# A change to a kernel

A Trainium2 kernel in Tile for eight cores. Each change is traced through the code before it is run; then its result is given, and at the end why.

## The inputs

From the reference program:

~~~python
D_MODEL = 1024
BATCH = 1
SEQ = 512
DEPTH = 1
CHUNK = 64
MEM_LEN = 256
NORM_EPS = 1e-6
GN_EPS = 1e-5
LRU_W = 512
LRU_BLOCKS = 8
LRU_BW = LRU_W // LRU_BLOCKS
CONV_W = 4
LRU_C = 8.0
CA_HEADS = 8
CA_HD = 64
CA_PREV = 8
CA_BAND = (CA_PREV + 1) * CHUNK
REL_CLIP = 128
RET_HEADS = 8
RET_HD = 64
RET_VD = 64
DIFF_HEADS = 4
DIFF_HD = 64
DIFF_VD = 2 * DIFF_HD
Q_BLOCK = 128
MX_HEADS = 4
MX_HD = 128
N_GROUPS = 4
EXP_PER_GROUP = 8
N_EXPERTS = N_GROUPS * EXP_PER_GROUP
TOP_K = 2
D_EXPERT = 512
MOE_BLOCK = 256
N_BRANCH = 4
BRANCH_W = 512
SPLIT_WIDTHS = (
    LRU_W, LRU_W,
    CA_HEADS * CA_HD, CA_HEADS * CA_HD, CA_HEADS * CA_HD,
    RET_HEADS * RET_HD, RET_HEADS * RET_HD, RET_HEADS * RET_VD, RET_HEADS * RET_VD,
    DIFF_HEADS * 2 * DIFF_HD, DIFF_HEADS * 2 * DIFF_HD, DIFF_HEADS * DIFF_VD,
    N_BRANCH * D_MODEL,
)
IN_COLS = sum(SPLIT_WIDTHS)
kernel_name = "hybrid_lru_chunkattn_retention_diffattn_hmoe"
~~~

The reference program's inputs, by name, type and shape, before any split over the cores:

~~~text
x: bfloat16 [1, 512, 1024]
mem: bfloat16 [1, 256, 1024]
norm_mix: bfloat16 [1, 1024]
w_in: bfloat16 [1, 1024, 10240]
conv_w: bfloat16 [1, 4, 512]
conv_b: bfloat16 [1, 512]
lru_wa: bfloat16 [1, 8, 64, 64]
lru_ba: bfloat16 [1, 512]
lru_wx: bfloat16 [1, 8, 64, 64]
lru_bx: bfloat16 [1, 512]
lru_lambda: bfloat16 [1, 512]
ca_rel_bias: bfloat16 [1, 8, 257]
diff_lambda: bfloat16 [1, 4, 64]
diff_subln: bfloat16 [1, 128]
w_branch: bfloat16 [1, 4, 512, 1024]
w_out: bfloat16 [1, 1024, 1024]
norm_mem: bfloat16 [1, 1024]
mem_norm: bfloat16 [1024]
w_mq: bfloat16 [1, 1024, 512]
w_mk: bfloat16 [1, 1024, 512]
w_mv: bfloat16 [1, 1024, 512]
w_mo: bfloat16 [1, 512, 1024]
norm_ffn: bfloat16 [1, 1024]
w_group: bfloat16 [1, 1024, 4]
b_group: bfloat16 [1, 4]
w_router: bfloat16 [1, 1024, 32]
b_router: bfloat16 [1, 32]
w1: bfloat16 [1, 32, 1024, 512]
w3: bfloat16 [1, 32, 1024, 512]
w2: bfloat16 [1, 32, 512, 1024]
final_norm: bfloat16 [1024]
~~~

## The kernel

This version passes the check below. Parts that the changes do not touch are left out, as marked.

~~~python
import numpy as np
import ml_dtypes
import concourse.bass as bass
from concourse import mybir
BF = mybir.dt.bfloat16
FH = mybir.dt.float16
F32 = mybir.dt.float32
U32 = mybir.dt.uint32
ALU = mybir.AluOpType
ACT = mybir.ActivationFunctionType
AX = mybir.AxisListType
ALLC = ("core_a", "core_b", "hbm")
GROUPS = [list(range(8))]
NEG = -1.0e30
CAP = 72
LOW = min(CAP, 64)
PAIR = 128
NXB = -(-(512 - LOW) // LOW)
def input_shard_spec():
    return {
        "conv_w": (None, None, ALLC),
        "conv_b": (None, ALLC),
        "lru_wa": (None, ALLC, None, None),
        "lru_ba": (None, ALLC),
        "lru_wx": (None, ALLC, None, None),
        "lru_bx": (None, ALLC),
        "lru_lambda": (None, ALLC),
        "ca_rel_bias": (None, ALLC, None),
        "mem": (None, "hbm", None),
        "w_mk": (None, None, ("core_a", "core_b")),
        "w_mv": (None, None, ("core_a", "core_b")),
        "w1": (None, ALLC, None, None),
        "w3": (None, ALLC, None, None),
        "w2": (None, ALLC, None, None),
    }
def _consts(nc):
    bf = ml_dtypes.bfloat16
    idn = np.eye(128, dtype=np.float32)
    q = np.arange(128)[:, None]
    u = np.arange(512)[None, :] - 384
    base = np.where(u <= q, u + 128, 2 * q - u + 128).astype(np.float32)
    base = np.where((u >= 64) & (q < 64), NEG, base)
    tri = np.kron(np.eye(2), np.triu(np.ones((64, 64)), 1))
    blk = np.kron(np.eye(2), np.ones((64, 64)))
    cb = np.concatenate([idn, idn[::-1], base, tri, blk, np.ones((128, 128))], axis=1).astype(bf)
    k = np.arange(128)[:, None]
    q2 = np.arange(512)[None, :]
    dec = np.where(q2 >= k, q2 - k, 1.0e6).astype(np.float32)
    slopes = 2.0 ** (-8.0 * np.arange(1, 5) / 4)
    logg = np.log(1.0 - 2.0 ** (-5.0 - np.arange(8)))
    pc = np.zeros((8, 128, 2), np.float32)
    for c in range(8):
        pc[c, :, 0] = slopes[c // 2]
        pc[c, :, 1] = logg[c]
    return (nc.inline_tensor(cb, name="k_cb"), nc.inline_tensor(dec, name="k_dec"),
            nc.inline_tensor(pc, name="k_pc"))
def kernel(tc, ins, outs):
    nc = tc.nc
    cb_d, dec_d, pc_d = _consts(nc)
    V, S, G, PE = nc.vector, nc.scalar, nc.gpsimd, nc.tensor
    mm = PE.matmul
    def stt(out, in0, scalar, in1, op0, op1, **kw):
        return V.scalar_tensor_tensor(out, in0, scalar, in1, op0, op1, **kw)
    with tc.sbuf_pool(name="base", bufs=1) as base, \
         tc.sbuf_pool(name="arena", bufs=1) as ar, \
         tc.psum_pool(name="ps", bufs=6) as pp:
        def ps(shape, dt=F32):
            return pp.tile(shape, dt, tag="ps", bufs=6, name="ps")
        def warm(n):
            pw = ps([128, 512])
            for _ in range(n):
                mm(pw[:], wz[:, 0:128], wz[:])
        def T(shape, dt, name):
            return base.tile(shape, dt, name=name)
        KB = 1024
        class Region:
            def __init__(self, start, size):
                self.start, self.end, self.cur = start, start + size, start
            def __call__(self, shape, dt, name, bufs=1, tag=None):
                n = int(np.prod(shape[1:])) * mybir.dt.size(dt)
                n = (n + 31) // 32 * 32
                o = self.cur
                self.cur += n * bufs
                assert self.cur <= self.end, (name, self.cur, self.end)
                return ar.tile(shape, dt, name=name, tag=tag or name, bufs=bufs, offset=o)
        RB = Region(0, 64 * KB)
# ... lines 87 to 91 left out
        wmo = RB([128, 4, 1024], BF, "wmo")
        ew = [None] * 4
        mo = None
        def load_up(reg, e, a=None):
            a = a or reg([128, 8, 1024], BF, f"w13_{e}")
            c = reg([128, 4, 1024], BF, f"w2_{e}")
            nc.sync.dma_start(out=a[:, :, 0:512], in_=ins["w1"][0, e].rearrange("(k p) n -> p k n", p=128))
            nc.sync.dma_start(out=a[:, :, 512:1024], in_=ins["w3"][0, e].rearrange("(k p) n -> p k n", p=128))
            ew[e] = (a, c)
        def load_down(e, k0=0, k1=4):
            nc.sync.dma_start(out=ew[e][1][:, k0:k1], in_=ins["w2"][0, e, 128 * k0:128 * k1].rearrange("(k p) n -> p k n", p=128))
        def load_expert(reg, e, a=None):
            load_up(reg, e, a)
            load_down(e)
        cb = T([128, 1152], BF, "cb")
        ident, jrev, abase = cb[:, 0:128], cb[:, 128:256], cb[:, 256:768]
        tri, blk, ones = cb[:, 768:896], cb[:, 896:1024], cb[:, 1024:1152]
        identh = T([128, 128], FH, "identh")
        prow = T([48, 128], BF, "prow")
# ... lines 111 to 113 left out
        prm = T([128, 48], F32, "prm")
        pc = T([128, 2], F32, "pc")
        brt = T([128, 36], BF, "brt")
        wrt = T([128, 8, 36], BF, "wrt")
# ... lines 118 to 136 left out
        G_MEM, G_FFN, G_FIN = 0, 8, 16
        CB, CS = 64 * KB, 100 * KB
        if True:
            RX = Region(CB, 16 * KB)
            R1 = Region(CB + 16 * KB, CS - 16 * KB)
            RL = Region(CB, 16 * KB)
            Q = R1
            ET = mybir.EngineType
# ... lines 145 to 147 left out
            ms.__enter__()
            hi64 = slice(64, 128)
            xin = RX([128, 4, 1024], BF, "xin")
            for t in range(4):
# ... lines 152 to 156 left out
            lamc = Q([128, 1], BF, "lamc")
            nc.scalar.dma_start(out=cb[:, 0:128], in_=cb_d[:, 0:128])
            nc.scalar.dma_start(out=pmix[:], in_=ins["norm_mix"][0].rearrange("(a b) -> a b", a=8))
            nc.scalar.dma_start(out=lamc[hi64], in_=ins["lru_lambda"][0].unsqueeze(1))
            for i, nm in enumerate(("conv_b", "lru_ba", "lru_bx")):
                nc.sync.dma_start(out=prow[29 + i:30 + i, 64:128], in_=ins[nm][:, :])
            nc.sync.dma_start(out=prow[25:29, 64:128], in_=ins["conv_w"][0])
            nc.sync.dma_start(out=cb[:, 128:1152], in_=cb_d[:, 128:1152])
            pid = nc.sync.partition_id()
            V.memset(wz[:], 0.0)
# ... lines 167 to 192 left out
            G.dma_start(out=wlr[64:128, 1, 64:128], in_=ins["lru_wx"][0, 0])
            for i, nm in enumerate(("norm_mem", "norm_ffn")):
                G.dma_start(out=prow[8 * i:8 * i + 8, :], in_=ins[nm][0].rearrange("(a b) -> a b", a=8))
            G.dma_start(out=prow[16:24, :], in_=ins["final_norm"][:].rearrange("(a b) -> a b", a=8))
            G.dma_start(out=prow[24:25, :], in_=ins["diff_subln"][:, :])
            frd = nc.dram_tensor("frow_d", [640], BF)
            off = dict(ax=0, ag=512, bq=1024, bk=1536, bv=2048, cq=2560, ck=3072, cv=3584, cg=4096, dq=4608, dk=5120, dv=5632, g=6144)
            def wsl(start, n):
                return ins["w_in"][0, :, bass.ds(start, n)].rearrange("(k p) n -> p k n", p=128)
            brev = Q([128, 512], BF, "brev")
            w1t = Q([128, 8, 128], BF, "wi1")
# ... lines 204 to 208 left out
            def load2(wt, lo, hi):
                nc.sync.dma_start(out=wt[:, :, 0:64], in_=wsl(pid * 64 + off[lo], 64))
                nc.sync.dma_start(out=wt[:, :, 64:128], in_=wsl(pid * 64 + off[hi], 64))
            nc.sync.dma_start(out=pc[:], in_=pc_d[bass.ds(pid, 1)].rearrange("a p c -> (a p) c"))
            load2(w3t, "bq", "dq")
            load2(w4t, "bk", "dk")
# ... lines 215 to 220 left out
            def rstd_pow(out, ssum, n, eps):
                t = base.tile(list(ssum.shape), F32, tag="rsm", bufs=4, name="rsm")
                V.tensor_scalar(t[:], ssum, 1.0 / n, eps, ALU.mult, ALU.add)
                G.tensor_tensor(out, t[:], mh[0:ssum.shape[0], 0:ssum.shape[1]], ALU.pow)
# ... lines 225 to 227 left out
            for t in range(4):
                if t % 2 == 1:
                    S.activation(xn[:, t], xin[:, t], ACT.Square, accum_out=ssx[:, t:t + 1])
                else:
                    stt(xn[:, t], xin[:, t], 1.0, xin[:, t], ALU.mult, ALU.mult, accum_out=ssx[:, t:t + 1])
            V.tensor_copy(identh[:], ident)
            V.tensor_scalar(id2[:], ident, 2.0, None, ALU.mult)
            ptm = ps([128, 8], BF)
            PE.transpose(ptm[:], pmix[:], ident[0:8, 0:8])
            for h in range(2):
                rstd_pow(rx[:, 2 * h:2 * h + 2], ssx[:, 2 * h:2 * h + 2], 1024.0, 1e-6)
            V.tensor_copy(gmix[:], ptm[:])
            for t in range(4):
                V.tensor_scalar(xn[:, t], xin[:, t], rx[:, t:t + 1], None, ALU.mult)
            frow = Q([1, 640], BF, "frow")
            G.tensor_copy(frow[:, 0:384], rel[:, 256:257].to_broadcast([1, 384]))
            rev = bass.AP(tensor=rel[:].tensor, offset=rel[:, 256:257].offset, ap=[rel[:].ap[0], (-1, 257)])
            G.tensor_copy(frow[:, 383:640], rev)
            G.dma_start(out=frd[:].unsqueeze(0), in_=frow[:])
            mmem = Q([128, 8], BF, "mmem")
            G.dma_start(out=mmem[:], in_=ins["mem_norm"][:].rearrange("(p k) -> p k", k=8))
            G.dma_start(out=dlam[:].rearrange("p a b -> p (a b)"), in_=ins["diff_lambda"][0].flatten().partition_broadcast(128))
            G.dma_start(out=brt[:, 0:4], in_=ins["b_group"][0].partition_broadcast(128))
            G.dma_start(out=brt[:, 4:36], in_=ins["b_router"][0].partition_broadcast(128))
            G.dma_start(out=wrt[:, :, 0:4], in_=ins["w_group"][0].rearrange("(k p) n -> p k n", p=128))
            G.dma_start(out=wrt[:, :, 4:36], in_=ins["w_router"][0].rearrange("(k p) n -> p k n", p=128))
            nc.sync.dma_start(out=brev[:], in_=bass.AP(tensor=frd, offset=0, ap=[(1, 128), (1, 512)]))
            nc.sync.dma_start(out=wgt[:], in_=wsl(pid * 512 + off["g"], 512))
            dec = Q([128, 512], F32, "dec")
            nc.sync.dma_start(out=dec[:], in_=dec_d[:, :])
            memt = Q([128, 1024], BF, "memt")
            wmk = Q([128, 8, 128], BF, "wmk")
            wmv = Q([128, 8, 128], BF, "wmv")
            nc.sync.dma_start(out=memt[:], in_=ins["mem"][0])
            nc.sync.dma_start(out=wmk[:], in_=ins["w_mk"][0].rearrange("(p k) n -> p k n", k=8))
            nc.sync.dma_start(out=wmv[:], in_=ins["w_mv"][0].rearrange("(p k) n -> p k n", k=8))
            nc.sync.dma_start(out=xmy[:], in_=ins["x"][0, bass.ds(pid * 64, 64), :])
            wb = ins["w_branch"][0]
            nc.sync.dma_start(out=wab[0:64], in_=wb[1].rearrange("(r p) n -> p r n", p=64))
            nc.sync.dma_start(out=wab[64:128], in_=wb[0].rearrange("(r p) n -> p r n", p=64))
            nc.sync.dma_start(out=wc[:], in_=wb[2].rearrange("(r p) n -> p r n", p=128))
            nc.sync.dma_start(out=wd[:], in_=wb[3].rearrange("(r p) n -> p r n", p=128))
            for h in range(2):
                nc.sync.dma_start(out=wout[:, 4 * h:4 * h + 4], in_=ins["w_out"][0, 512 * h:512 * h + 512].rearrange("(k p) n -> p k n", p=128))
            nc.sync.dma_start(out=wmq[:, 0:4], in_=ins["w_mq"][0, 0:512].rearrange("(k p) n -> p k n", p=128))
            hT = Q([128, 8, 512], FH, "hT")
            pts = [ps([128, 2, 512], FH) for _ in range(4)]
            for t in range(4):
                for k in range(8):
                    PE.transpose(pts[k // 2][:, k % 2, 128 * t:128 * t + 128], xn[:, t, 128 * k:128 * k + 128], identh[:])
            for k in range(8):
                if k in (2, 3, 6):
                    S.activation(hT[:, k], pts[k // 2][:, k % 2], ACT.Copy, scale=gmix[:, k:k + 1])
                else:
                    V.tensor_scalar(hT[:, k], pts[k // 2][:, k % 2], gmix[:, k:k + 1], None, ALU.mult)
            def proj(wt):
                p = ps([128, 512])
                for k in range(8):
                    mm(p[:], wt[:, k], hT[:, k], start=(k == 0), stop=(k == 7))
                return p
            islope = Q([128, 128], BF, "islope")
            dcw = Q([128, 4, 128], FH, "dcw")
            vv = Q([128, 4, 256], FH, "vv")
            def s8(ap):
                return ap.rearrange("p (s c) -> p s c", s=8)
            p = proj(w3t)
            S.mul(bq[0:64], p[0:64], 0.125)
            V.tensor_scalar(dq[hi64], p[hi64], 0.125, None, ALU.mult)
            V.tensor_scalar(islope[:], ident, pc[:, 0:1], None, ALU.mult)
            p = proj(w4t)
            S.copy(bdk[:], p[:])
            def params():
                pt = ps([128, 48], BF)
                PE.transpose(pt[:], prow[:], ident[0:48, 0:48])
                V.tensor_copy(prm[:], pt[:])
                V.tensor_scalar(lr[hi64, 6:8], prm[hi64, 30:32], 0.5, None, ALU.mult)
                for j in range(4):
                    V.tensor_scalar(dcw[:, j], ident, prm[:, 25 + j:26 + j], None, ALU.mult)
                V.tensor_scalar(sub8[:], prm[:, 24:25], 0.8, None, ALU.mult)
            nsp = lr[hi64, 5:6]
            sp_ = Q([128, 8], F32, "sp_")
            def lc(i):
                return sp_[hi64, i:i + 1]
            def f_sp0():
                stt(lc(0), lamc[hi64], -1.0, lamc[hi64], ALU.mult, ALU.min)
                S.activation(lc(1), lc(0), ACT.Exp)
                V.tensor_scalar(lr[hi64, 3:4], lamc[hi64], -1.0, 0.0, ALU.mult, ALU.max)
            def f_sp1():
                V.tensor_scalar(lc(2), lc(1), 2.0, None, ALU.add)
                V.reciprocal(lc(3), lc(2))
                stt(lc(4), lc(1), 2.0, lc(3), ALU.mult, ALU.mult)
                S.activation(lc(5), lc(4), ACT.Exp)
                V.tensor_scalar(lc(6), lc(1), 1.0, None, ALU.add)
            def f_sp2():
                V.tensor_tensor(lc(2), lc(6), lc(5), ALU.add)
                V.tensor_tensor(lc(0), lc(6), lc(5), ALU.subtract)
                V.reciprocal(lc(3), lc(2))
                V.tensor_tensor(lc(0), lc(0), lc(3), ALU.mult)
                stt(lc(4), lc(0), 2.0, lc(4), ALU.mult, ALU.add)
            def f_sp3():
                V.tensor_tensor(lr[hi64, 4:5], lc(4), lr[hi64, 3:4], ALU.add)
                V.tensor_scalar(nsp, lr[hi64, 4:5], -4.0, None, ALU.mult)
            def f_p1():
                p = proj(w1t)
                S.copy(xr[hi64, 3:515], p[hi64])
                V.tensor_copy(cq[0:64], p[0:64])
            cgt = Q([128, 4, 64], F32, "cgt")
            cgs = Q([128, 4, 64], F32, "cgs")
            def f_v(t):
                p = ps([128, 320])
                for k in range(8):
                    mm(p[:], hT[:, k, 128 * t:128 * t + 128], wvt[:, k], start=(k == 0), stop=(k == 7))
                if t % 2 == 0:
                    S.copy(vv[:, t], p[:, 0:256])
                else:
                    V.tensor_copy(vv[:, t], p[:, 0:256])
                S.activation(cgt[:, t], p[:, 256:320], ACT.Tanh, scale=0.5)
                stt(cgs[:, t], cgt[:, t], 1.0, p[:, 256:320], ALU.add, ALU.mult)
            def f_conv():
                p = ps([128, 512])
                for j in range(4):
                    mm(p[:], dcw[:, j], xr[:, j:j + 512], start=(j == 0), stop=(j == 3))
                S.activation(xc[hi64], p[hi64], ACT.Identity, bias=prm[hi64, 29:30])
# ... lines 351 to 355 left out
            def f_lru1():
                pr, pi = ps([128, 512]), ps([128, 512])
                mm(pr[:], wlr[:, 0], xc[:])
                mm(pi[:], wlr[:, 1], xc[:])
                S.activation(tr[hi64], pr[hi64], ACT.Tanh, bias=lr[hi64, 6:7], scale=0.5)
                S.activation(ti[hi64], pi[hi64], ACT.Tanh, bias=lr[hi64, 7:8], scale=0.5)
            def f_lru2():
                S.activation(av[hi64], tr[hi64], ACT.Exp, bias=nsp, scale=nsp)
                S.activation(tt_[hi64], tr[hi64], ACT.Tanh, bias=nsp, scale=nsp)
                S.activation(tr[hi64], av[hi64], ACT.Square)
                stt(cv[hi64], ti[hi64], 1.0, xc[hi64], ALU.add, ALU.mult)
            def f_lru3():
                stt(tt_[hi64], tr[hi64], 1.0, tt_[hi64], ALU.add, ALU.mult)
            def f_lru4():
                S.activation(tr[hi64], tt_[hi64], ACT.Sqrt, scale=-0.25)
            def f_lru5():
                V.tensor_tensor(cv2[hi64], cv[hi64], tr[hi64], ALU.mult)
            def f_lru6():
                V.tensor_tensor_scan(hs[hi64], av[hi64], cv2[hi64], 0.0, ALU.mult, ALU.add)
            def f_lru7():
                stt(sy[hi64, :, 0, :], s8(hs[hi64]), 0.5, s8(g1[hi64]), ALU.mult, ALU.mult)
            def f_p2():
                p = proj(w2t)
                V.tensor_copy(xg[hi64], p[hi64])
                S.mul(ck[0:64], p[0:64], 0.125)
                G.tensor_tensor(g1[hi64], xg[hi64], xg[hi64], ALU.mult)
                G.tensor_scalar(g2[hi64], g1[hi64], 0.044715, 1.0, ALU.mult, ALU.add)
                G.tensor_tensor(g1[hi64], g2[hi64], xg[hi64], ALU.mult)
            def f_gelu():
                S.activation(g2[hi64], g1[hi64], ACT.Tanh, scale=0.7978845608028654)
            def f_gelu2():
                stt(g1[hi64], g2[hi64], 1.0, xg[hi64], ALU.add, ALU.mult)
            def f_gate_mm(j):
                p = ps([128, 512])
                for k in range(8):
                    mm(p[:], wgt[:, k, 128 * j:128 * j + 128], hT[:, k], start=(k == 0), stop=(k == 7))
                return p
            def f_gate_act(j, p):
                S.activation(sg[:, :, j, :], s8(p[:]), ACT.Tanh, scale=0.5)
            def f_gate(j):
                f_gate_act(j, f_gate_mm(j))
# ... lines 397 to 402 left out
            def A1(n):
                w, i = tiles[n]
                nk = 128 * (i + 1)
                if i == 3:
                    pos[w] = pp.tile([128, 512], F32, tag="ac", bufs=2, name="ac")
                qt, bl, br = (bq, jrev, brev[:]) if w == 0 else (dq, islope[:], abase)
                sp = ps([128, 512])
                mm(sp[:, 0:nk], qt[:, 128 * i:128 * i + 128], bdk[:, 0:nk], start=True, stop=False)
                mm(sp[:, 0:nk], bl, br[:, 512 - nk:512], start=False, stop=True)
                V.tensor_reduce(sts[n][:, 0:1], sp[:, 0:nk], axis=AX.X, op=ALU.max, negate=True)
                S.activation(pes[n % 3][:, 0:nk], sp[:, 0:nk], ACT.Exp, bias=sts[n][:, 0:1], accum_out=sts[n][:, 1:2])
            def A2(n):
                nk = 128 * (tiles[n][1] + 1)
                V.reciprocal(sts[n][:, 2:3], sts[n][:, 1:2])
                V.tensor_scalar(pns[n % 3][:, 0:nk], pes[n % 3][:, 0:nk], sts[n][:, 2:3], None, ALU.mult)
            def B(n):
                w, i = tiles[n]
                nk = 128 * (i + 1)
                ptp = ps([128, 512], FH)
                for kb in range(i + 1):
                    PE.transpose(ptp[:, 128 * kb:128 * kb + 128], pns[n % 3][:, 128 * kb:128 * kb + 128], identh[:])
                if n in (0, 4, 5, 6):
                    S.copy(pTs[n % 3][:, 0:nk], ptp[:, 0:nk])
                else:
                    V.tensor_copy(pTs[n % 3][:, 0:nk], ptp[:, 0:nk])
            def C(n):
                w, i = tiles[n]
                for kb in range(i + 1):
                    lv = vv[:, kb, 0:128] if w == 0 else vv[:, kb, 128:256]
                    mm(pos[w][:, 128 * i:128 * i + 128], lv, pTs[n % 3][:, 128 * kb:128 * kb + 128], start=(kb == 0), stop=(kb == i))
                if i == 0:
                    if w == 0:
                        S.copy(sy[0:64, :, 0, :], s8(pos[w][0:64]))
                    else:
                        S.copy(sy[:, :, 2, :], s8(pos[w][:]))
            sd = Q([128, 4, 512], FH, "sd")
            dtab = dec
            on0 = Q([128, 4, 64], F32, "on0")
            on = Q([128, 4, 2, 64], FH, "on")
            def f_ret1(kb):
                nq = 512 - 128 * kb
                sp = ps([128, 512])
                mm(sp[:, 0:nq], ck[:, 128 * kb:128 * kb + 128], cq[:, 128 * kb:512])
                V.tensor_tensor(sd[:, kb, 0:nq], sp[:, 0:nq], dtab[:, 0:nq], ALU.mult)
# ... lines 447 to 462 left out
            def f_ret2b(po, ba, rc):
                nmr = Q([128, 4], F32, "nmr")
                stt(nmr[:], ba[:, :, 0], -1.0, rc[:], ALU.mult, ALU.mult)
                for i in range(4):
                    V.tensor_scalar(on0[:, i], po[:, i], rc[:, i:i + 1], nmr[:, i:i + 1], ALU.mult, ALU.add)
            def f_ret2c():
                for d in range(2):
                    stt(on[:, :, d], on0[:], 0.5, cgs[:], ALU.mult, ALU.mult)
            def f_ret3():
                ptp = ps([128, 512], FH)
                for i in range(4):
                    PE.transpose(ptp[:, 128 * i:128 * i + 128], on[:, i].rearrange("p a b -> p (a b)"), identh[:])
                V.tensor_copy(sy[:, :, 1, :], s8(ptp[:]))
# ... lines 476 to 479 left out
            def f_mem1():
                S.activation(mT[:].rearrange("p a b -> p (a b)"), memt[:], ACT.Square, accum_out=msm[:, 0:1])
                rstd_pow(msm[:, 1:2], msm[:, 0:1], 1024.0, 1e-6)
                V.tensor_copy(mmf[:], mmem[:])
            def f_mem2a():
                V.tensor_scalar(memn, memt[:], msm[:, 1:2], None, ALU.mult)
            def f_mem2b():
                for kh in range(2):
                    pt = ps([128, 4, 128], FH)
                    for k4 in range(4):
                        PE.transpose(pt[:, k4], memn.rearrange("p (c k) -> p k c", k=8)[:, 4 * kh + k4], identh[:])
                    V.tensor_tensor(mT[:, 4 * kh:4 * kh + 4], pt[:], mmf[:, 4 * kh:4 * kh + 4].unsqueeze(2).to_broadcast([128, 4, 128]), ALU.mult)
            def f_mem3():
                pk = ps([128, 2, 128])
                for k in range(8):
                    mm(pk[:, 0], wmk[:, k], mT[:, k], start=(k == 0), stop=(k == 7))
                for k in range(8):
                    mm(pk[:, 1], mT[:, k], wmv[:, k], start=(k == 0), stop=(k == 7))
                S.copy(skv[:].rearrange("p (a b) -> p a b", a=2), pk[:])
            def f_x():
                pt = ps([128, 8, 64], BF)
                for k in range(8):
                    PE.transpose(pt[:, k], xmy[:, 128 * k:128 * k + 128], ident[0:64, 0:64])
                S.copy(xT[:], pt[:])
            dl = Q([128, 8], F32, "dl")
            dlt = Q([128, 64], F32, "dlt")
            def f_dlam1():
                for i in range(2):
                    stt(dlt[:], dlam[:, 2 * i], 1.0, dlam[:, 2 * i + 1], ALU.mult, ALU.mult, accum_out=dl[:, i:i + 1])
                S.activation(dl[:, 2:4], dl[:, 0:2], ACT.Exp)
            def f_dlam2():
                V.tensor_sub(dl[:, 4:5], dl[:, 3:4], dl[:, 2:3])
                V.tensor_scalar(nlam[:], dl[:, 4:5], 0.2, None, ALU.subtract)
            A1(0); f_sp0()
            f_p1(); params()
# ... lines 515 to 518 left out
            A1(3); A2(2); f_sp3(); f_mem1()
            S.activation(dtab[:], dec[:], ACT.Exp, scale=pc[:, 1:2])
            f_p2(); C(0); B(1); f_lru1()
            V.memset(brev[hi64, 448:512], NEG)
# ... lines 523 to 534 left out
        with tc.collective(replica_groups=GROUPS, shared_outs=[ry[:], rg[:], rkv[:]], sems=3) as cc:
# ... lines 536 to 541 left out
            V.memset(lg[:], NEG)
            G.iota(thr[:], pattern=[[LOW, 16]], base=0, channel_multiplier=0, allow_small_or_imprecise_dtypes=True)
            G.iota(it32[:], pattern=[[1, 96]], base=0, channel_multiplier=0, allow_small_or_imprecise_dtypes=True)
            for e in range(4):
                V.tensor_scalar(ith[:, e], it32[:, 0:CAP], -1.0 if e % 2 else 1.0, float(CAP) if e % 2 else 1.0, ALU.mult, ALU.add)
            wmqh = wmq[:].bitcast(FH)
            cc.remote_dma_broadcast_einops(rkv[:], skv[:], remote_sem=s1, repeat="R p c -> S p R c")
# ... lines 549 to 553 left out
            RE = Region(CB, 16 * KB)
            E2 = Region(CB + 40 * KB, 24 * KB)
            R2 = Region(CB + 64 * KB, 27 * KB)
            Q = RE
            load_up(Region(CB + 16 * KB, 24 * KB), 1)
            E3 = Region(0, 24 * KB)
            def fl(t):
                return t[:].rearrange("p a b -> p (a b)")
            def gk(b):
                return rg[:, 2 * b:2 * b + 2].rearrange("p r j c -> p (r j c)")
            ryv = ry[:].rearrange("p (h m) j c -> p h m j c", m=2)
            od = Q([128, 4, 64], F32, "od")
# ... lines 566 to 574 left out
            pss = pp.tile([64, 4], F32, tag="ac", bufs=2, name="ac")
            def ab(d):
                ds_ = slice(128 * d, 128 * d + 128)
                for r in range(8):
                    mm(pb[:, d], wab[0:64, r, ds_], ry[0:64, r, 0, :], start=(r == 0), stop=(r == 7))
                    mm(pa[:, d], wab[hi64, r, ds_], ry[hi64, r, 0, :], start=(r == 0), stop=(r == 7))
# ... lines 581 to 593 left out
        if True:
# ... lines 595 to 598 left out
            def cproj(d):
                for j in range(4):
                    mm(pc_[:, d], wc[:, j, 128 * d:128 * d + 128], yc[:, j], start=(j == 0), stop=(j == 3))
            for d in range(4):
                cproj(d)
            prd = pp.tile([128, 256], F32, tag="ac", bufs=2, name="ac")
# ... lines 605 to 613 left out
            po = [pp.tile([128, 4, 64], F32, tag="ac", bufs=2, name="ac") for _ in range(2)]
            warm(4)
            stt(m[2][:], gk(2), 1.0, fl(pc_), ALU.add, ALU.mult)
            mg = Q([128, 8, 64], FH, "mg")
            for hh in range(2):
                c = slice(256 * hh, 256 * hh + 256)
                if hh == 0:
                    V.tensor_add(m[2][:], m[2][:], m[0][:])
                stt(m[3][:, c], gk(3)[:, c], 1.0, fl(pds[hh]), ALU.add, ALU.mult)
                V.tensor_add(fl(mg)[:, c], m[3][:, c], m[2][:, c])
            x1h = Q([128, 8, 64], FH, "x1h")
            Q = R2
# ... lines 626 to 628 left out
            for d in range(8):
                pz = po[d // 4][:, d % 4]
                mm(pz, id2[:], xT[:, d], start=True, stop=False)
                for k in range(8):
                    mm(pz, wout[:, k, 128 * d:128 * d + 128], mg[:, k], start=False, stop=(k == 7))
# ... lines 634 to 638 left out
            V.tensor_scalar(x1[:, 0:4], po[0][:], 0.5, None, ALU.mult)
            V.tensor_tensor(x1l[:], x1[:], x1h[:], ALU.subtract)
            def gain(col):
                return prm[:, col:col + 8].unsqueeze(2).to_broadcast([128, 8, 64])
            def norm_sums(sq):
                pn_ = ps([128, 1])
                for hh in range(2):
                    for d in range(8):
                        mm(pn_[64 * hh:64 * hh + 64, :], sq[:, d], ones[:, 0:1], start=(d == 0), stop=(d == 7))
                return pn_
            pq = ps([128, 4, 64])
            for h in range(4):
# ... lines 651 to 654 left out
            pn1 = norm_sums(sq1)
            r1 = Q([128, 1], F32, "n1r")
            rstd_pow(r1[:], pn1[:], 1024.0, 1e-6)
            psc = ps([128, 2, 256])
            for h in range(4):
                mm(psc[64 * (h // 2):64 * (h // 2) + 64, h % 2], qm[:, h], rkv[:, 2 * h:2 * h + 2, 0:128])
            sm = Q([128, 8], F32, "sm")
            for hh in range(2):
                V.tensor_reduce(sm[:, hh:hh + 1], psc[:, hh], axis=AX.X, op=ALU.max, negate=True)
                V.tensor_scalar(sm[:, 2 + hh:3 + hh], sm[:, hh:hh + 1], r1[:], None, ALU.mult)
            px = [pp.tile([128, 4, 64], F32, tag="ac", bufs=2, name="ac") for _ in range(2)]
            warm(9)
            pm = Q([128, 2, 256], FH, "pm")
            pmn = Q([128, 2, 256], FH, "pmn")
            for hh in range(2):
                S.activation(pm[:, hh], psc[:, hh], ACT.Exp, bias=sm[:, 2 + hh:3 + hh], scale=r1[:], accum_out=sm[:, 4 + hh:5 + hh])
            ptm = ps([128, 4, 128], FH)
            pmT = Q([128, 4, 128], FH, "pmT")
            for hh in range(2):
                V.reciprocal(sm[:, 6 + hh:7 + hh], sm[:, 4 + hh:5 + hh])
                V.tensor_scalar(pmn[:, hh], pm[:, hh], sm[:, 6 + hh:7 + hh], None, ALU.mult)
                for mb in range(2):
                    PE.transpose(ptm[:, 2 * hh + mb], pmn[:, hh, 128 * mb:128 * mb + 128], identh[:])
            warm(2)
            S.copy(pmT[:, 0:2], ptm[:, 0:2])
            V.tensor_copy(pmT[:, 2:4], ptm[:, 2:4])
            pom = ps([128, 4, 64])
            for h in (0, 2, 1, 3):
                for mb in range(2):
                    mm(pom[:, h], rkv[:, 2 * h + mb, 128:256], pmT[:, 2 * (h % 2) + mb, 64 * (h // 2):64 * (h // 2) + 64], start=(mb == 0), stop=(mb == 1))
            om = Q([128, 4, 64], FH, "om")
            S.copy(om[:], pom[:])
            x2 = Q([128, 8, 64], F32, "x2")
            xh = Q([128, 8, 64], FH, "xh")
            xl = Q([128, 8, 64], FH, "xl")
            xg2 = Q([128, 8, 64], F32, "xg2")
            sq2 = Q([128, 8, 64], BF, "sq2")
            for d in range(8):
                pz = px[d // 4][:, d % 4]
                mm(pz, identh[:], x1h[:, d], start=True, stop=False)
                mm(pz, identh[:], x1l[:, d], start=False, stop=False)
                for k in range(4):
                    mm(pz, wmo[:, k, 128 * d:128 * d + 128], om[:, k], start=False, stop=(k == 3))
            def gainh(col, hh):
                return prm[:, col + 4 * hh:col + 4 * hh + 4].unsqueeze(2).to_broadcast([128, 4, 64])
            for hh in range(2):
                h4 = slice(4 * hh, 4 * hh + 4)
                S.copy(x2[:, h4], px[hh][:])
                S.activation(sq2[:, h4], x2[:, h4], ACT.Square)
                V.tensor_tensor(xh[:, h4], x2[:, h4], gainh(G_FFN, hh), ALU.mult)
            for hh in range(2):
                h4 = slice(4 * hh, 4 * hh + 4)
                V.tensor_tensor(xg2[:, h4], x2[:, h4], gainh(G_FFN, hh), ALU.mult)
                if hh == 0:
                    V.tensor_tensor(xl[:, h4], xg2[:, h4], xh[:, h4], ALU.subtract)
            pn2 = norm_sums(sq2)
            ptt = ps([128, 4, 128], FH)
            for d in range(8):
                PE.transpose(ptt[64 * (d // 4):64 * (d // 4) + 64, d % 4], xh[:, d], identh[:])
            r2 = Q([128, 1], F32, "n2r")
            rstd_pow(r2[:], pn2[:], 1024.0, 1e-6)
            V.tensor_tensor(xl[:, 4:8], xg2[:, 4:8], xh[:, 4:8], ALU.subtract)
            tS = Q([128, 512], FH, "tS")
            S.activation(tS[:], ptt[:].rearrange("p a b -> p (a b)"), ACT.Copy, scale=r2[:])
            plg = ps([128, 36])
            for hh in range(2):
                for d in range(8):
                    mm(plg[64 * hh:64 * hh + 64], xh[:, d], wrt[:, d], start=(d == 0), stop=False)
                for d in range(8):
                    mm(plg[64 * hh:64 * hh + 64], xl[:, d], wrt[:, d], start=False, stop=(d == 7))
            rT = Q([128, 8, 512], FH, "rT")
            rW = Q([128, 8, 4], F32, "rW")
            rM = Q([128, 8, 4], BF, "rM")
            stt(lg[:, 0:4], plg[:, 0:4], r2[:], brt[:, 0:4], ALU.mult, ALU.add)
            stt(lg[:, 8:40], plg[:, 4:36], r2[:], brt[:, 4:36], ALU.mult, ALU.add)
            gm = Q([128, 8], F32, "gm")
            gi = Q([128, 8], U32, "gi")
            V.max(gm[:], lg[:, 0:8])
            V.max_index(gi[:], gm[:], lg[:, 0:8])
            ng = Q([128, 4], F32, "ng")
            V.tensor_scalar(ng[:, 0:1], gm[:, 0:1], -1.0, None, ALU.mult)
            ge = Q([128, 4], F32, "ge")
            S.activation(ge[:], lg[:, 0:4], ACT.Exp, bias=ng[:, 0:1], accum_out=ng[:, 1:2])
            gif = Q([128, 1], F32, "gif")
            V.tensor_copy(gif[:], gi[:, 0:1])
            ngm = Q([128, 4], F32, "ngm")
            V.tensor_scalar(ngm[:], it32[:, 0:4], gif[:], NEG, ALU.not_equal, ALU.mult)
            el = Q([128, 4, 8], F32, "el")
            V.tensor_tensor(el[:], lg[:, 8:40].rearrange("p (g e) -> p g e", g=4), ngm[:].unsqueeze(2).to_broadcast([128, 4, 8]), ALU.add)
            em = Q([128, 8], F32, "em")
            ei = Q([128, 8], U32, "ei")
            elf = el[:].rearrange("p g e -> p (g e)")
            V.max(em[:], elf)
            V.max_index(ei[:], em[:], elf)
            wv = Q([128, 6], F32, "wv")
            V.tensor_sub(wv[:, 0:1], em[:, 1:2], em[:, 0:1])
            S.activation(wv[:, 1:2], wv[:, 0:1], ACT.Exp)
            S.activation(junk[:, 0:1], junk[:, 1:2], ACT.Silu)
            eif = Q([128, 2], F32, "eif")
            V.tensor_copy(eif[:], ei[:, 0:2])
            sM = Q([128, 32], BF, "sM")
            sM1 = Q([128, 32], F32, "sM1")
            V.tensor_scalar(sM1[:], it32[:, 0:32], eif[:, 0:1], None, ALU.is_equal)
            stt(sM[:], it32[:, 0:32], eif[:, 1:2], sM1[:], ALU.is_equal, ALU.add)
            V.tensor_copy(ew[1][1][0:1, 0, 0:1], sM[0:1, 0:1])
            load_down(1)
            load_up(E2, 2)
            load_up(E3, 3)
            load_down(2)
            load_down(3)
            stt(wv[:, 2:3], wv[:, 1:2], 1.0, ng[:, 1:2], ALU.add, ALU.mult)
            V.reciprocal(wv[:, 3:4], wv[:, 2:3])
            V.tensor_tensor(wv[:, 4:5], wv[:, 3:4], wv[:, 1:2], ALU.mult)
            sW = Q([128, 32], F32, "sW")
            sW1 = Q([128, 32], F32, "sW1")
            V.tensor_scalar(sW1[:], it32[:, 0:32], eif[:, 0:1], wv[:, 3:4], ALU.is_equal, ALU.mult)
            V.tensor_scalar(sW[:], it32[:, 0:32], eif[:, 1:2], wv[:, 4:5], ALU.is_equal, ALU.mult)
            V.tensor_add(sW[:], sW[:], sW1[:])
            warm(10)
            with tc.collective(replica_groups=GROUPS, shared_outs=[rT[:], rM[:], rW[:]], sems=3) as cc:
                s1, s2, s3 = cc.sems
                cc.remote_dma_broadcast_einops(rT[:], tS[:], remote_sem=s1, repeat="R p f -> S p R f")
                cc.remote_dma_broadcast_einops(rM[:], sM[:].rearrange("p (s g) -> p s g", s=8), remote_sem=s2, rearrange="R p S g -> S p R g")
                cc.remote_dma_broadcast_einops(rW[:], sW[:].rearrange("p (s g) -> p s g", s=8), remote_sem=s3, rearrange="R p S g -> S p R g")
                cc.wait_inc(s2, 16, acquire=[rM[:]])
                cc.wait_inc(s1, 16, acquire=[rT[:]])
                cc.wait_inc(s3, 16, acquire=[rW[:]])
            Q = Region(24 * KB, 32 * KB)
            R3 = Region(CB + 16 * KB, 24 * KB)
            R4 = Region(CB + 40 * KB, 24 * KB)
            ovf = Region(56 * KB, 8 * KB)([128, 8, 8, 64], FH, "ovf")
            msk = rM
            pcnt = ps([128, 4])
            for r in range(8):
                mm(pcnt[:], blk, msk[:, r], start=(r == 0), stop=(r == 7))
            ppos = ps([128, 8, 4])
            mm(ppos[:], tri, msk[:], start=True, stop=False)
            for r in range(7):
                mm(ppos[:, r + 1:8], blk, msk[:, r].unsqueeze(1).to_broadcast([128, 7 - r, 4]), start=False, stop=(r == 6))
# ... lines 794 to 798 left out
            xe = Q([128, 8, 4 * CAP], FH, "xe")
            def onehot(o, it, sl, r, rows=slice(0, 128)):
                V.tensor_tensor(o[rows, r], it[rows], sl[rows, r].unsqueeze(2).to_broadcast([rows.stop - rows.start, 4, CAP]), ALU.is_equal)
            psum2 = Q([128, 2], F32, "psum2")
# ... lines 803 to 814 left out
            acc = [ps([128, 4 * CAP]) for _ in range(6)] + [pp.tile([128, 4 * CAP], F32, tag="ac", bufs=2, name="ac") for _ in range(2)]
            def gmm(d, r):
                mm(acc[2 * d][:], rT[0:64, r, 128 * d:128 * d + 128], oh[0:64, r].rearrange("p e c -> p (e c)"), start=(r == 0), stop=(r == 7))
                mm(acc[2 * d + 1][:], rT[hi64, r, 128 * d:128 * d + 128], oh[hi64, r].rearrange("p e c -> p (e c)"), start=(r == 0), stop=(r == 7))
# ... lines 819 to 830 left out
            limv = lim[:].rearrange("p a b -> p (a b)")
            V.tensor_tensor(cex[:], cnt[:].rearrange("p a b -> p (a b)"), limv, ALU.subtract)
            V.tensor_reduce(cmx[:], cex[:], axis=AX.X, op=ALU.max)
            V.tensor_scalar(cge[:, 0:NXB], thr[:, 0:NXB], cmx[:], None, ALU.is_lt)
            V.reduce_sum(nxf[:], cge[:, 0:NXB], axis=AX.X)
# ... lines 836 to 851 left out
            for e in range(4):
                pad = slice(0, 128 - CAP) if e % 2 else slice(CAP, 128)
                S.copy(hds[e][:, :, pad], wz[:, 0:4 * (128 - CAP)].rearrange("p (f c) -> p f c", f=4))
            x2h = Region(CB + 68 * KB, KB)([128, 8, 64], FH, "x2h")
            S.copy(x2h[:], x2[:])
            def hslot(e):
                return hds[e][:, :, 128 - CAP:128] if e % 2 else hds[e][:, :, 0:CAP]
            def f_ohw(o):
                ov_ = o[0:64].rearrange("p r (q z) c -> p r q z c", z=2)
                wv_ = rWh[0:64].rearrange("p r (q z) -> p r q z", z=2)
                def wb_(z):
                    return wv_[:, :, :, z].unsqueeze(3).to_broadcast([64, 8, 2, CAP])
                G.memset(ohw[:, :, :, CAP:128], 0.0)
                G.tensor_tensor(ohw[:, :, :, 0:CAP], ov_[:, :, :, 0], wb_(0), ALU.mult)
                G.tensor_tensor(oht[:], ov_[:, :, :, 1], wb_(1), ALU.mult)
                od_ = ohw[:, :, :, 128 - CAP:128]
                G.tensor_tensor(od_, od_, oht[:], ALU.add)
            def f_ot(q):
                pt = ps([128, 512], FH)
                for r in range(8):
                    PE.transpose(pt[:, 64 * r:64 * r + 64], ohw[:, r, q], identh[0:64, 0:64])
                S.copy(ot[:, q], pt[:])
            def f_hu(e, xe):
                w13 = ew[e][0]
                ph_, pu = ps([128, 4, CAP]), ps([128, 4, CAP])
                cs = slice(e * CAP, e * CAP + CAP)
                for z, pz in ((0, ph_), (512, pu)):
                    for f in range(4):
                        for k in (3, 7, 0, 4, 1, 5, 2, 6):
                            mm(pz[:, f], w13[:, k, z + 128 * f:z + 128 * f + 128], xe[:, k, cs], start=(k == 3), stop=(k == 6))
                sl = sls[:, 4 * (e % 2):4 * (e % 2) + 4]
                S.activation(sl, ph_[:], ACT.Silu)
                V.tensor_tensor(hslot(e), sl, pu[:], ALU.mult)
            def f_w2(q):
                for n in range(2):
                    py = ps([128, 512])
                    for e in (2 * q, 2 * q + 1):
                        for f in range(4):
                            mm(py[:], hds[e][:, f], ew[e][1][:, f, 512 * n:512 * n + 512], start=(e % 2 == 0 and f == 0), stop=(e % 2 == 1 and f == 3))
                    if n == 0:
                        S.copy(ye[:, q, 0:512], py[:])
                    else:
                        V.tensor_copy(ye[:, q, 512:1024], py[:])
            parts = [(0, 1, 4, 5), (2, 3, 6, 7)]
            def f_experts(oh, xe):
                f_ohw(oh)
                f_hu(0, xe)
                f_hu(1, xe)
                f_hu(2, xe)
                f_w2(0)
                f_hu(3, xe)
                f_ot(0)
                f_ot(1)
                f_w2(1)
            def f_comb(d):
                p = ps([128, 512])
                for q in range(2):
                    mm(p[:], ye[:, q, 128 * d:128 * d + 128], ot[:, q], start=(q == 0), stop=(q == 1))
                return p
            def sched():
                return tc.manual_schedule(engines={ET.SP, ET.Activation, ET.DVE, ET.PE})
            RV = Region(CB, 16 * KB)
            oh2 = RV([128, 8, 4, CAP], FH, "oh2")
            xe2 = RV([128, 8, 4 * CAP], FH, "xe2")
            itx = RV([128, 4, CAP], FH, "itx")
            szs = [RV([128, 8, 4, 64], FH, "sz0"), Region(CB + 64 * KB, 4 * KB)([128, 8, 4, 64], FH, "sz1")]
            mo.__exit__(None, None, None)
            with tc.If(nx > 0, preferred_fallthrough_block=False) as cond:
# ... lines 920 to 922 left out
                V.tensor_tensor(itx[:], itx[:], ith[:], ALU.add)
                V.tensor_tensor(slot[:], slot[:], limv.unsqueeze(1).to_broadcast([128, 8, 4]), ALU.subtract)
                with tc.For_i(0, nx, 1):
                    for r in range(8):
                        onehot(oh2, itx, slot, r)
                    V.tensor_scalar(slot[:], slot[:], float(LOW), None, ALU.subtract)
                    for d in range(4):
                        a0, a1 = ps([128, 4 * CAP]), ps([128, 4 * CAP])
# ... lines 931 to 939 left out
                with sched():
                    f_experts(oh, xe)
                    for q in range(2):
                        for i, d in enumerate(parts[q]):
                            V.tensor_tensor(szs[q][:, :, i, :], f_comb(d)[:].rearrange("p (s c) -> p s c", s=8), ovf[:, d], ALU.add)
            with cond.Else():
                with sched():
                    f_experts(oh, xe)
                    for q in range(2):
                        for i, d in enumerate(parts[q]):
                            pv = f_comb(d)[:].rearrange("p (s c) -> p s c", s=8)
                            if i % 2 == 0:
                                V.tensor_copy(szs[q][:, :, i, :], pv)
                            else:
                                S.copy(szs[q][:, :, i, :], pv)
            mo = sched()
# ... lines 956 to 960 left out
            r3 = R3([128, 1], F32, "n3r")
            rFs = [R4([128, 8, 256], FH, f"rF{i}") for i in range(2)]
            rR = R4([128, 8, 1], F32, "rR")
            oF = R4([128, 8, 512], BF, "oF")
            def hqj(ap, q):
                return ap.rearrange("p (h q j) c -> p h q j c", h=2, q=2)[:, :, q]
            with tc.collective(replica_groups=GROUPS, shared_outs=[rzs[0][:], rzs[1][:], rFs[0][:], rFs[1][:], rR[:]], sems=5) as cc:
                for q in range(2):
                    cc.remote_dma_broadcast_einops(rzs[q][:], szs[q][:], remote_sem=cc.sems[q], rearrange="R p S d c -> S p R d c")
                pxs = []
                for q in range(2):
                    p = ps([128, 256])
                    mm(p[:], identh[:], hqj(x2h[:], q), start=True, stop=False)
                    pxs.append(p)
                ptfs = [ps([128, 2, 128], FH) for _ in range(2)]
                pn3 = ps([128, 1])
                def f_sum(q, rs):
                    for r in rs:
                        mm(pxs[q][:], identh[:], rzs[q][:, r].rearrange("p d c -> p (d c)"), start=False, stop=(r == 7))
                def f_xf(q):
                    p = pxs[q]
                    V.tensor_tensor(xfs[q][:].rearrange("p (h j) c -> p h j c", h=2), p[:].rearrange("p (h j c) -> p h j c", h=2, j=2),
                                    prm[:, G_FIN:G_FIN + 8].rearrange("p (h q j) -> p h q j", h=2, q=2)[:, :, q].unsqueeze(3).to_broadcast([128, 2, 2, 64]), ALU.mult)
                    S.activation(sq3s[q][:].rearrange("p a b -> p (a b)"), p[:], ACT.Square)
                def f_fin(q):
                    for j in range(2):
                        for h in range(2):
                            PE.transpose(ptfs[q][64 * h:64 * h + 64, j], xfs[q][:, 2 * h + j], identh[:])
                    V.tensor_copy(fSs[q][:], ptfs[q][:].rearrange("p a b -> p (a b)"))
                    cc.remote_dma_broadcast_einops(rFs[q][:], fSs[q][:], remote_sem=cc.sems[2 + q], repeat="R p f -> S p R f")
                cc.wait_inc(cc.sems[0], 16, acquire=[rzs[0][:]])
                cc.wait_inc(cc.sems[1], 16, acquire=[rzs[1][:]])
                f_sum(0, range(8))
                f_xf(0)
                f_sum(1, range(4))
                f_fin(0)
                f_sum(1, range(4, 8))
                f_xf(1)
                f_fin(1)
                for hh in range(2):
                    for q in range(2):
                        for i in range(4):
                            mm(pn3[64 * hh:64 * hh + 64, :], sq3s[q][:, i], ones[:, 0:1], start=(q == 0 and i == 0), stop=(q == 1 and i == 3))
                rstd_pow(r3[:], pn3[:], 1024.0, 1e-6)
                cc.remote_dma_broadcast_einops(rR[:], r3[:], remote_sem=cc.sems[4], repeat="R p f -> S p R f")
                cc.wait_inc(cc.sems[2], 16, acquire=[rFs[0][:]])
                cc.wait_inc(cc.sems[3], 16, acquire=[rFs[1][:]])
                cc.wait_inc(cc.sems[4], 16, acquire=[rR[:]])
            ov = outs[0][0].rearrange("(r p) (h f) -> h p r f", p=64, h=2)
            k = 0
            for r0, r1 in ((0, 2), (2, 5), (5, 8)):
                for r in range(r0, r1):
                    for q in range(2):
                        o = oF[:, r, 256 * q:256 * q + 256]
                        if k % 3 == 2:
                            S.activation(o, rFs[q][:, r], ACT.Copy, scale=rR[:, r])
                        else:
                            V.tensor_scalar(o, rFs[q][:, r], rR[:, r], None, ALU.mult)
                        k += 1
                for h in range(2):
                    nc.sync.dma_start(out=ov[h, :, r0:r1], in_=oF[64 * h:64 * h + 64, r0:r1])
        mo.__exit__(None, None, None)
~~~

## The check

Each version is built for the chip and then run in the instruction-level simulator with its race detector on. The run must end, and the outputs must be finite and agree with the reference within bounds. A version can fail by a data race, a semaphore race, a deadlock, NaN or inf, wrong values, a read of memory that it has not written, or a refusal by the build. The simulator fills memory that was never written with NaN and refuses most reads of bytes that still belong to an earlier tile. Tile gives a tile its slot at its first write; tiles of one tag take their slots in the order in which the code first writes them, while other ready work may be reordered; a deadlock over slots is found when the kernel is built.

## Change 1, to the kernel above

~~~diff
--- before.py
+++ after.py
@@ -43,20 +43,16 @@
     tri = np.kron(np.eye(2), np.triu(np.ones((64, 64)), 1))
     blk = np.kron(np.eye(2), np.ones((64, 64)))
     cb = np.concatenate([idn, idn[::-1], base, tri, blk, np.ones((128, 128))], axis=1).astype(bf)
-    k = np.arange(128)[:, None]
-    q2 = np.arange(512)[None, :]
-    dec = np.where(q2 >= k, q2 - k, 1.0e6).astype(np.float32)
     slopes = 2.0 ** (-8.0 * np.arange(1, 5) / 4)
     logg = np.log(1.0 - 2.0 ** (-5.0 - np.arange(8)))
     pc = np.zeros((8, 128, 2), np.float32)
     for c in range(8):
         pc[c, :, 0] = slopes[c // 2]
         pc[c, :, 1] = logg[c]
-    return (nc.inline_tensor(cb, name="k_cb"), nc.inline_tensor(dec, name="k_dec"),
-            nc.inline_tensor(pc, name="k_pc"))
+    return (nc.inline_tensor(cb, name="k_cb"), nc.inline_tensor(pc, name="k_pc"))
 def kernel(tc, ins, outs):
     nc = tc.nc
-    cb_d, dec_d, pc_d = _consts(nc)
+    cb_d, pc_d = _consts(nc)
     V, S, G, PE = nc.vector, nc.scalar, nc.gpsimd, nc.tensor
     mm = PE.matmul
     def stt(out, in0, scalar, in1, op0, op1, **kw):
@@ -254,7 +250,10 @@
             nc.sync.dma_start(out=brev[:], in_=bass.AP(tensor=frd, offset=0, ap=[(1, 128), (1, 512)]))
             nc.sync.dma_start(out=wgt[:], in_=wsl(pid * 512 + off["g"], 512))
             dec = Q([128, 512], F32, "dec")
-            nc.sync.dma_start(out=dec[:], in_=dec_d[:, :])
+            G.iota(dec[:], pattern=[[1, 512]], base=0, channel_multiplier=-1, allow_small_or_imprecise_dtypes=True)
+            dneg = Q([128, 128], F32, "dneg")
+            G.tensor_scalar(dneg[:], dec[:, 0:128], 0.0, 1.0e6, ALU.is_lt, ALU.mult)
+            G.tensor_tensor(dec[:, 0:128], dec[:, 0:128], dneg[:], ALU.max)
             memt = Q([128, 1024], BF, "memt")
             wmk = Q([128, 8, 128], BF, "wmk")
             wmv = Q([128, 8, 128], BF, "wmv")
@@ -697,16 +696,15 @@
                     mm(pz, wmo[:, k, 128 * d:128 * d + 128], om[:, k], start=False, stop=(k == 3))
             def gainh(col, hh):
                 return prm[:, col + 4 * hh:col + 4 * hh + 4].unsqueeze(2).to_broadcast([128, 4, 64])
-            for hh in range(2):
-                h4 = slice(4 * hh, 4 * hh + 4)
+            a4, b4 = slice(0, 4), slice(4, 8)
+            for hh, h4 in enumerate((a4, b4)):
                 S.copy(x2[:, h4], px[hh][:])
                 S.activation(sq2[:, h4], x2[:, h4], ACT.Square)
-                V.tensor_tensor(xh[:, h4], x2[:, h4], gainh(G_FFN, hh), ALU.mult)
-            for hh in range(2):
-                h4 = slice(4 * hh, 4 * hh + 4)
-                V.tensor_tensor(xg2[:, h4], x2[:, h4], gainh(G_FFN, hh), ALU.mult)
-                if hh == 0:
-                    V.tensor_tensor(xl[:, h4], xg2[:, h4], xh[:, h4], ALU.subtract)
+            V.tensor_tensor(xh[:, a4], x2[:, a4], gainh(G_FFN, 0), ALU.mult)
+            V.tensor_tensor(xg2[:, a4], x2[:, a4], gainh(G_FFN, 0), ALU.mult)
+            V.tensor_tensor(xh[:, b4], x2[:, b4], gainh(G_FFN, 1), ALU.mult)
+            G.tensor_tensor(xg2[:, b4], x2[:, b4], gainh(G_FFN, 1), ALU.mult)
+            V.tensor_tensor(xl[:, a4], xg2[:, a4], xh[:, a4], ALU.subtract)
             pn2 = norm_sums(sq2)
             ptt = ps([128, 4, 128], FH)
             for d in range(8):
@@ -761,7 +759,9 @@
             load_up(E2, 2)
             load_up(E3, 3)
             load_down(2)
-            load_down(3)
+            for n in range(2):
+                c = slice(512 * n, 512 * n + 512)
+                nc.sync.dma_start(out=ew[3][1][:, :, c], in_=ins["w2"][0, 3, :, c].rearrange("(k p) n -> p k n", p=128))
             stt(wv[:, 2:3], wv[:, 1:2], 1.0, ng[:, 1:2], ALU.add, ALU.mult)
             V.reciprocal(wv[:, 3:4], wv[:, 2:3])
             V.tensor_tensor(wv[:, 4:5], wv[:, 3:4], wv[:, 1:2], ALU.mult)
@@ -992,9 +992,9 @@
                 cc.wait_inc(cc.sems[1], 16, acquire=[rzs[1][:]])
                 f_sum(0, range(8))
                 f_xf(0)
-                f_sum(1, range(4))
+                f_sum(1, range(2))
                 f_fin(0)
-                f_sum(1, range(4, 8))
+                f_sum(1, range(2, 8))
                 f_xf(1)
                 f_fin(1)
                 for hh in range(2):
@@ -1008,15 +1008,17 @@
                 cc.wait_inc(cc.sems[4], 16, acquire=[rR[:]])
             ov = outs[0][0].rearrange("(r p) (h f) -> h p r f", p=64, h=2)
             k = 0
-            for r0, r1 in ((0, 2), (2, 5), (5, 8)):
-                for r in range(r0, r1):
+            for r0 in (0, 2, 4, 6):
+                for r in range(r0, r0 + 2):
                     for q in range(2):
                         o = oF[:, r, 256 * q:256 * q + 256]
-                        if k % 3 == 2:
+                        if k == 0:
                             S.activation(o, rFs[q][:, r], ACT.Copy, scale=rR[:, r])
+                        elif k % 4 == 3 and k > 4:
+                            G.tensor_scalar(o, rFs[q][:, r], rR[:, r], None, ALU.mult)
                         else:
                             V.tensor_scalar(o, rFs[q][:, r], rR[:, r], None, ALU.mult)
                         k += 1
                 for h in range(2):
-                    nc.sync.dma_start(out=ov[h, :, r0:r1], in_=oF[64 * h:64 * h + 64, r0:r1])
+                    (nc.sync if h == 0 else nc.scalar).dma_start(out=ov[h, :, r0:r0 + 2], in_=oF[64 * h:64 * h + 64, r0:r0 + 2])
         mo.__exit__(None, None, None)
~~~

### Trace

1. Hunks in order.
 - `_consts`: drops `dec` and its numpy `k`, `q2`; returns two tensors, and `cb_d, pc_d` unpacks two.
 - Phase one: the `dec` load on `nc.sync` becomes `G.iota` plus two Pool operations, with a new tile `dneg` [128,128] F32 (512 bytes per partition) from `Q`, which is `R1`.
 - After the memory-attention output: Vector order changes, and `xg2[:, 4:8]` moves to Pool.
 - Expert 3's `w2` load: split by columns instead of one `load_down(3)`.
 - Last collective: `f_sum(1, ...)` is split 2/6 instead of 4/4.
 - Output: pairs of `r`; multiplies spread over Scalar, Vector and Pool; stores split between `nc.sync` and `nc.scalar`.

2. Consts. Does anything else use the dropped names? In `_consts`, `base` uses `q` and `u`, and the loop uses `c`; `k` and `q2` served only `dec`. In the kernel, the printed use of `dec_d` was the replaced DMA. Returned order is `k_cb`, `k_pc`, matching the unpack.

3. Values of `dec`. The iota with step 1, base 0 and multiplier -1 gives q - p at partition p, column q. Row 0 is 0..511; row 64 is -64..447; row 127 is -127..384. The old table held q - k where q >= k, else 1e6.
 - `dneg` on columns 0:128 is (value < 0) * 1e6. At row 64, column 10: -54 gives 1e6, and max(-54, 1e6) is 1e6. Column 64: 0 gives 0, and the max is 0. Column 100: 36 gives 0, and the max is 36.
 - Columns 128 and up are at least 128 - 127 = 1, so they need no masking.
 - Every entry equals the old table's and is exact in fp32.
 Then `S.activation(dtab[:], dec[:], ACT.Exp, scale=pc[:, 1:2])` sees at the weakest, core 7, log(1 - 2^-12) * 1e6, about -244, whose exp is 0 in fp32. Values are unchanged.

4. Order and legality of those Pool operations. Is the read of `dec[:, 0:128]` after the iota ordered? The Trainium skill's GPSIMD page warns that consecutive Pool instructions are no barrier between the cores. Core k works on partitions 16k..16k+15 of each instruction here, so each core reads only what it wrote itself; besides, Tile tracks `dec` and `dneg` as written and read and adds its semaphores. The in-place max reads and writes one identical access pattern. All operands lie in SBUF. The kernel already issues on Pool an F32-style iota (`it32`), a two-operation `tensor_scalar` (`f_p2`) and `tensor_tensor`; `is_lt` and `max` are elementwise comparisons, and no rule of the skill forbids them there.
 The first reader is the Exp after `A1(3); ... f_mem1()`, and it reads `dec` under the same name, after the `max` in code order. `f_ret1` reads `dtab`, the same tile. Does Pool now hold something back in a cycle? The three operations wait on nothing but Pool's own work; the preceding Pool instructions are DMA issues and `frow`, none of which depends on `dec`. The sync queue loses one DMA and gains no wait. No cycle forms.

5. `dneg` space. `R1` holds 84 KiB and `Region` asserts on overflow. The lines allocating several phase-one tiles are left out, so the total cannot be formed; the growth is 512 bytes. Tiles after `dec` move by 512 bytes, still inside `R1`. Could a shifted tile now overlap a later region such as `E2` or `R2` in a new way? Those regions already cover R1's range with tiles first written after the first collective in code; Tile makes such writes wait for the releases of whatever overlaps. The printed late readers, such as `wout`, are not allocated in the shifted printed lines. What remains is the unseen total.

6. FFN gain. First the loop: for hh = 0 and 1, Scalar copies `px[hh]` to `x2` and squares it into `sq2`; `h4` is (0:4) then (4:8). Then Vector writes `xh[a4]`, `xg2[a4]`, `xh[b4]`, Pool writes `xg2[b4]`, and Vector writes `xl[a4]`.
 Who writes each operand before its read? `x2[b4]` by Scalar; `xg2[a4]` by Vector before `xl[a4]`; `xg2[b4]` by Pool before the kept line `V.tensor_tensor(xl[:, 4:8], xg2[:, 4:8], xh[:, 4:8], ALU.subtract)`, a cross-engine dependency for Tile. Could Pool touch PSUM? `x2` and `prm` are SBUF; `px` is read only by `S.copy`. The broadcast of `prm` has step 0 on the last dimension, as `wb_` has on Pool. Pool then runs the `pow` of `rstd_pow(r2...)`, which needs Vector's `t`; Vector's `t` line precedes the `xl[4:8]` line, and Pool's `xg2[b4]` needs only Scalar. Either Pool order finishes. Both engines compute the product in fp32 with one multiply, so `xl` keeps its meaning.

7. Expert 3. `ew[3][1]` is [128,4,1024]. For n = 0, c = 0:512; for n = 1, c = 512:1024. The source [512,512] rearranges to [128,4,512], equal to the destination slice. Both halves are filled before `f_w2(1)` reads `ew[3][1][:, f, 512*n:...]`. `ew[3]` is set by `load_up(E3, 3)` earlier. Rebinding `c` and `n` at kernel level: printed closures take their own `n`, and `load_up` has its own `c`.

8. Split sum. Does the accumulation stay whole? `pxs[1]` opens with `start=True` on the identity matmul, adds r = 0,1, then r = 2..7, with `stop` at r = 7: eight terms, none twice. Between them `f_fin(0)` transposes into `ptfs[0]`, a different `ps` tile and so another bank; the skill's PSUM page says a transpose clears the bits of its own bank only, which leaves the open group alone. Live `ps` tiles are 2 + 2 + 1 = 5 of 6, as before. The wait on `cc.sems[1]` precedes both parts.

9. Output. With k = 2r + q, r0 = 0 gives k = 0..3: Scalar at 0, Vector at 1, 2, 3 (3 fails `k > 4`). r0 = 2 gives k = 4..7, Pool at 7. r0 = 4 gives Pool at 11, and r0 = 6 Pool at 15. Each of 16 blocks of `oF` is written once. Pool reads `rFs[1][:, r]` (FH) and `rR[:, r]`, a [128,1] F32 scalar, and writes BF: all SBUF. `rR` and `rFs` are acquired by `cc.wait_inc(cc.sems[2..4], 16, acquire=...)` before this code, so Pool's reads follow those.
 Stores: h = 0 on sync and h = 1 on scalar write disjoint column halves, with rows r0..r0+1; shapes are [64,2,512] both sides. Scalar's first store waits on Vector's k = 1..3, and later ones on Vector and Pool; neither engine waits on Scalar except by reading nothing it writes after k = 0. No ring closes.

10. Weighing. No fault was found on the printed lines. The riskiest new access is Pool's write of `xg2[:, b4]` read by Vector's `xl[:, 4:8]`, closed by Tile's dependency on `xg2`. Remaining doubt: the unseen total of `R1`, and the builder's acceptance of the new Pool operations. The forecast is that the version passes.

Verdict before the run: it passes the check (chance of passing: 85 in 100).

### Result

The version was refused by the build.

~~~text
AssertionError: tensor_tensor on nc.gpsimd: max with in0 dt.float32, in1 dt.float32 and out dt.float32 has no Pool-engine datapath: with a floating-point out the Pool engine runs only pow, or add, subtract and mult on floating-point inputs (neuron-cc: NCC_IBIR766 "the Pool engine only supports pow/add/subtract/mult for float TensorTensor", or NCC_IXCG966 / NCC_IXCG083 when in0 is a 32- or 64-bit integer); use nc.vector.tensor_tensor
~~~

## Trying a fix

The message refuses a `tensor_tensor` on `nc.gpsimd` with op max and float32 for both inputs and the output; with a floating-point output Pool allows only pow, add, subtract and mult. The added line `G.tensor_tensor(dec[:, 0:128], dec[:, 0:128], dneg[:], ALU.max)` is the only printed match; the change's other Pool `tensor_tensor`, on `xg2[:, b4]`, is a mult. A repair must make every entry with q < p large and leave the others exact, with an operation Pool has. `dneg` is 1.0e6 where q - p is negative and 0 elsewhere, so an add does this: masked entries become 999873 to 999999, the rest gain 0. Vector could run the max, but the add keeps the table on Pool and adds no Vector work or cross-engine wait.

~~~diff
--- before.py
+++ after.py
@@ -254,5 +254,5 @@
             dneg = Q([128, 128], F32, "dneg")
             G.tensor_scalar(dneg[:], dec[:, 0:128], 0.0, 1.0e6, ALU.is_lt, ALU.mult)
-            G.tensor_tensor(dec[:, 0:128], dec[:, 0:128], dneg[:], ALU.max)
+            G.tensor_tensor(dec[:, 0:128], dec[:, 0:128], dneg[:], ALU.add)
             memt = Q([128, 1024], BF, "memt")
             wmk = Q([128, 8, 128], BF, "wmk")
~~~

Add is on the message's list, and both sums and inputs are exact in fp32. The weakest masked exponent, core 7 at 999873, is about -244, so its Exp is still 0. Operands, tiles and order are unchanged. Risks that the refusal may have hidden are the unprinted total of `R1` with 512 more bytes, and the later Pool `tensor_scalar` multiplies with a per-partition scalar and a BF output. A pass is likely. Chance of passing: 84 in 100.

The patched version was refused by the build.

~~~text
ValueError: Not enough space for pool "arena" with 155.0625 kb per partition, max_allocated=0 in MemoryType.SB. There was 154.78125 kb per partition left
Pool allocated at kernel.py:61
~~~

### A second try, on top of the first

The refused max is gone, and its cause was right; the build now reaches the pool sizing, where a second fault shows. Pool `arena` asks for 155.0625 kb per partition and 154.78125 are left: 288 bytes too many. The change adds one arena tile, `dneg` [128, 128] F32 from `Q`, which is `R1`, 512 bytes per partition. As 155.0625 lies past the 155 kb where `R2` can end, `R1` likely sets the size; without `dneg` it asks for 154.5625 and fits by 224 bytes. A BF `dneg` of 256 bytes would still be 32 over. So the repair must give the mask no space of its own: it goes into `dec[:, 128:256]`, and a second iota with base 128 then writes columns 128 to 511.

~~~diff
--- before.py
+++ after.py
@@ -251,8 +251,8 @@
             nc.sync.dma_start(out=wgt[:], in_=wsl(pid * 512 + off["g"], 512))
             dec = Q([128, 512], F32, "dec")
-            G.iota(dec[:], pattern=[[1, 512]], base=0, channel_multiplier=-1, allow_small_or_imprecise_dtypes=True)
-            dneg = Q([128, 128], F32, "dneg")
-            G.tensor_scalar(dneg[:], dec[:, 0:128], 0.0, 1.0e6, ALU.is_lt, ALU.mult)
-            G.tensor_tensor(dec[:, 0:128], dec[:, 0:128], dneg[:], ALU.add)
+            G.iota(dec[:, 0:128], pattern=[[1, 128]], base=0, channel_multiplier=-1, allow_small_or_imprecise_dtypes=True)
+            G.tensor_scalar(dec[:, 128:256], dec[:, 0:128], 0.0, 1.0e6, ALU.is_lt, ALU.mult)
+            G.tensor_tensor(dec[:, 0:128], dec[:, 0:128], dec[:, 128:256], ALU.add)
+            G.iota(dec[:, 128:512], pattern=[[1, 384]], base=128, channel_multiplier=-1, allow_small_or_imprecise_dtypes=True)
             memt = Q([128, 1024], BF, "memt")
             wmk = Q([128, 8, 128], BF, "wmk")
~~~

With `dneg` gone, `R1` returns to the size of the kernel that fitted. The second iota gives 128 + j - p, the same q - p as before, and Tile orders it after the add that reads the mask; every operand starts at partition 0, so each core meets only its own partitions. New risks are the non-zero iota base and one more Pool instruction, and a later fault that the space refusal hid. A pass is likely. Chance of passing: 87 in 100.

The patched version passed the check.

The run confirms that the build accepts the add and the smaller pool, and that the patched version passes the check; it was not run on a chip. The patch cures both faults: the table stays on Pool with no tile of its own for the mask. It gives up nothing of the change beyond one more Pool instruction and masked entries slightly below 1e6. No other printed place needs the mend. That `R1` sets the size of the pool is inferred, since some lines that allocate its tiles are left out; the pass agrees with it. No run tested the other hunks alone.

## Why change 1 failed

Two rules decide the case, and both come from the build's messages. The first is Pool's list of operations for a two-tensor instruction with a floating-point output. Before the change, the masked table came ready from `dec_d`, so no maximum ran on Pool.

The second was hidden by the first: the whole `arena` pool has to fit in what SBUF has left per partition. `Region` asserts only against its own end, and `R1` ends at 164 KB, beyond the space that is left, so its assertion can hold while the pool does not fit. Before the change the table's tile stood in `R1` without a mask beside it, and the pool fitted.

The masked entries may differ from 1e6, since they serve only as exponents: all of them still give an exp of 0 in fp32.

On a chip. The build refuses this version, so no program exists and nothing reaches a chip.

The trace in hindsight. Step 4 went wrong. It closed the failing line with "`is_lt` and `max` are elementwise comparisons, and no rule of the skill forbids them there", a closure on the absence of a rule. It also took the kernel's existing Pool `tensor_tensor` calls as cover without comparing operations. The printed ones use `ALU.mult` in `f_p2`, `ALU.pow` in `rstd_pow`, and `ALU.mult` and `ALU.add` in `f_ohw`; none uses max. That pattern was a visible warning, though the printed code does not state the rule itself. Step 10 named "the builder's acceptance of the new Pool operations" as a remaining doubt but did not single out max.

Step 4 also treated `is_lt` and max alike. They stand in different instructions: `is_lt` is in `G.tensor_scalar`, which the patched version keeps.

Step 4 listed the preceding Pool instructions as DMA issues and `frow` only. The `pow` operations of the two earlier `rstd_pow` calls come before them on Pool and wait for Vector; they do not depend on `dec`, so its finding of no cycle is untouched.

Step 5 rightly left the unseen total open and put the growth at 512 bytes, but it weighed that growth against the 84 KiB of `R1`. The limit that bound was the pool's space in SBUF, which the printed lines do not give. A temporary tile was avoidable: `dec[:, 128:256]` could hold the mask before its own values were written.

Step 3's arithmetic for `dec` is right.

To carry over. When a change puts a float two-tensor operation on the Pool engine, check the operation itself, not only memory and dtype: per the message, with a floating-point out only pow is accepted, or add, subtract and mult on floating-point inputs. When it also adds a temporary tile, weigh the tile against the space left for the whole pool, not only against its region, and look first for bytes of an existing tile that are still free.
